# A change to a kernel

A Trainium2 kernel in raw Bass. Each change is traced through the code before it is run; then its result is given, and at the end why.

## The inputs

From the reference program:

~~~python
D_MODEL = 1024
BATCH = 1
SEQ = 2048
DEPTH = 2
DEC_BATCH = 1
DEC_SEQ = 64
PAST_LEN = 1024
CHUNK = 64
Q_BLOCK = 128
EPS = 1e-6
ROPE_BASE = 10000.0
MLA_HEADS = 8
QK_NOPE = 64
QK_ROPE = 32
V_HEAD = 64
Q_LORA = 384
KV_LORA = 256
M_HEADS = 4
M_DK = 64
M_DV = 128
G_HEADS = 8
G_DK = 128
G_DV = 128
CONV_W = 4
MIX_A = MLA_HEADS * V_HEAD + M_HEADS * M_DV
MIX_C = G_HEADS * G_DV
G_CONV_CH = 2 * G_HEADS * G_DK + G_HEADS * G_DV
IN_A_SIZES = (Q_LORA, KV_LORA, QK_ROPE, M_HEADS * M_DK, M_HEADS * M_DK, M_HEADS * M_DV,
              M_HEADS, M_HEADS, M_HEADS * M_DV, MIX_A)
IN_C_SIZES = (G_CONV_CH, G_HEADS, G_HEADS, MIX_C)
IN_A_DIM = sum(IN_A_SIZES)
IN_C_DIM = sum(IN_C_SIZES)
kernel_name = 'hybrid_mla_mlstm_gdn_stream_step'
~~~

The reference program's inputs, by name, type and shape:

~~~text
x_prompt: float32 [1, 2048, 1024]
x_sample: float32 [1, 64, 1024]
c_prompt: float32 [1, 1024]
c_sample: float32 [1, 1024]
cache_kv_latent: float32 [1, 1024, 256]
cache_k_rope: float32 [1, 1024, 32]
state_mlstm_C: float32 [1, 4, 64, 128]
state_mlstm_n: float32 [1, 4, 64]
state_mlstm_m: float32 [1, 4]
state_gdn_S: float32 [1, 8, 128, 128]
state_gdn_conv: float32 [1, 3, 3072]
a_w_ada: float32 [1024, 3072]
a_b_ada: float32 [3072]
a_g_norm: float32 [1024]
a_w_in: float32 [1024, 3240]
a_g_q_a: float32 [384]
a_w_q_b: float32 [384, 8, 96]
a_g_kv_a: float32 [256]
a_w_kv_b: float32 [256, 8, 128]
a_b_i: float32 [4]
a_b_f: float32 [4]
a_g_out: float32 [4, 128]
a_w_out: float32 [1024, 1024]
c_w_ada: float32 [1024, 3072]
c_b_ada: float32 [3072]
c_g_norm: float32 [1024]
c_w_in: float32 [1024, 4112]
c_w_conv: float32 [4, 3072]
c_a_log: float32 [8]
c_dt_bias: float32 [8]
c_g_out: float32 [128]
c_w_out: float32 [1024, 1024]
g_final: float32 [1024]
~~~

## The kernel

This version passes the check below. Parts that the changes do not touch are left out, as marked.

~~~python
from contextlib import ExitStack
import concourse.bass as bass
from concourse import mybir
F32 = mybir.dt.float32
ALU = mybir.AluOpType
ACT = mybir.ActivationFunctionType
AXX = mybir.AxisListType.X
P = 128
D = 1024
SEQ = 2048
DEC = 64
PAST = 1024
KD = D // P
NT = SEQ // P
NP = PAST // P
TS = NT
# ... lines 17 to 21 left out
GH, GD, GC = 8, 128, 3072
# ... lines 23 to 27 left out
PROMPT, SAMPLE = 0, 1
# ... lines 29 to 31 left out
def rows(t):
    return DEC if isinstance(t, int) and t == TS else P
class Chain:
    def __init__(self, eng, sem, per_round=0):
        self.eng, self.sem, self.n, self.base, self.k = eng, sem, per_round, 0, 0
# ... lines 37 to 67 left out
    def rows(self, pe, j):
        nc = self.nc
        pe.wait_ge(self.w_in[j], 16)
        for k in range(KD):
            for q in (2 * j, 2 * j + 1):
                mm = nc.tensor.matmul(self.ps_row[32 * q:32 * q + 2, :], self.K["silu_c"][:, k:16:KD],
                                      self.w[j][:, k, q % 2 * 512:(q % 2 + 1) * 512],
                                      start=(k == 0), stop=(k == KD - 1))
        mm.then_inc(self.row_done, 1)
# ... lines 77 to 96 left out
class Past:
    def __init__(self, nc, ctx, K):
# ... lines 99 to 110 left out
        (self.w_in, self.c_in, self.turned, self.turned_out, self.v_done, self.v_out, self.k_done, self.k_out,
         self.st_v, self.st_k, self.own) = (nc.alloc_semaphore("b_" + n) for n in (
# ... lines 113 to 126 left out
        nc, ident, pst = self.nc, self.K["consts"][:, 0, :], self.pst[t % 2]
# ... lines 128 to 160 left out
        cols = slice(t * P, (t + 1) * P)
# ... lines 162 to 169 left out
        cols = slice(t * P, (t + 1) * P)
# ... lines 171 to 174 left out
def setup(nc, io, sc, K):
    with ExitStack() as ctx:
        def sb(name, shape):
            return ctx.enter_context(nc.sbuf_tensor(name, shape, F32))
# ... lines 179 to 184 left out
        past = Past(nc, ctx, K)
        consts_in, vec_in, bcast_in, cols_done, cols_out, silu_t, silu_done, own, zeroed, zero_set, pad_stored, first_in = (
            nc.alloc_semaphore(f"p0_{n}") for n in
            ("consts_in", "vec_in", "bcast_in", "cols_done", "cols_out", "silu_t", "silu_done", "own", "zeroed",
             "zero_set", "pad_stored", "first_in"))
# ... lines 190 to 253 left out
            nc.vector.tensor_copy(K["cols"][:, :], ps_vec[:, 0:83]).then_inc(cols_out, 1)
# ... lines 255 to 288 left out
        for dst, c0 in ((wk, 0), (wv, DN)):
# ... lines 290 to 293 left out
def project_a(nc, io, sc, K):
    with ExitStack() as ctx:
        def sb(name, shape):
            return ctx.enter_context(nc.sbuf_tensor("a_" + name, shape, F32))
# ... lines 298 to 308 left out
        hT = [sb(f"hT{u}", [P, KD, P]) for u in range(2)]
# ... lines 310 to 327 left out
        pst = [ctx.enter_context(nc.psum_tensor(f"a_pst{i}", [P, 4, P], F32)) for i in range(2)]
        psp = [ctx.enter_context(nc.psum_tensor(f"a_psp{i}", [P, 512], F32)) for i in range(2)]
        bank = [ctx.enter_context(nc.psum_tensor(f"a_bank{i}", [P, 512], F32)) for i in range(4)]
# ... lines 331 to 333 left out
        x_in = [sem(f"x_in{u}") for u in range(2)]
        x_squared, x_mean, x_rstd, x_scaled, xT_done, hT_done = (
            sem(n) for n in ("x_squared", "x_mean", "x_rstd", "x_scaled", "xT_done", "hT_done"))
# ... lines 337 to 343 left out
        freed = [sem(f"freed{b}") for b in range(4)]
# ... lines 345 to 358 left out
        ident = K["consts"][:, 0, :]
# ... lines 360 to 433 left out
        def _(pe):
# ... lines 435 to 446 left out
            def proj(t, u, name, c0, w):
                n = rows(t)
                o, done = claim(name, t)
                weights, at = columns(c0)
# ... lines 451 to 454 left out
            def proj_two(t, u, one, two):
                banks = [(*claim(name, t), c0, w) for name, c0, w in (one, two)]
                for k in range(KD):
                    for b, (o, done, c0, w) in enumerate(banks):
                        weights, at = columns(c0)
# ... lines 460 to 532 left out
        def _(act):
# ... lines 534 to 541 left out
            def turned_x(t, u):
                n = rows(t)
                s = PROMPT if n == P else SAMPLE
                for k in range(KD):
                    if k % 4 == 0:
                        act.wait_ge(xT_done, 2 * t + 1 + k // 4)
                    ins = nc.scalar.activation(hT[u][:, k, :n], pst[k // 4][:, k % 4, :n], ACT.Identity,
# ... lines 549 to 557 left out
            def body(t, u, i, nxt):
# ... lines 559 to 562 left out
                for name, src, width, col in (("qa", qa, QL, 0), ("ckr", ckr, KVL, 1)):
                    b, c = slot(name, t)
                    act.wait_ge(freed[b], c)
                    ins = nc.scalar.activation(junk[:n, 0:width], src[:n, 0:width], ACT.Square,
# ... lines 567 to 610 left out
        def _(dve):
# ... lines 612 to 625 left out
            def body(t, u, i, nxt):
# ... lines 627 to 667 left out
                x1, x2 = qf[:n, :, DN:DN + 16], qf[:n, :, DN + 16:]
# ... lines 669 to 692 left out
                if n == P:
                    o, free = take("ada", t)
                    dve.wait_ge(ada_in[u], 64 * (i + 1))
                    for g in range(2):
                        ins = nc.vector.tensor_tensor(b_ada[u][:, g * P:(g + 1) * P], o[32 * g:32 * g + 2, 0:P],
# ... lines 698 to 700 left out
def attend(nc, io, sc, K):
    with ExitStack() as ctx:
        def sb(name, shape):
            return ctx.enter_context(nc.sbuf_tensor("c_" + name, shape, F32))
        def sem(name):
            return nc.alloc_semaphore("c_" + name)
        MASKED = DQ + 1
# ... lines 708 to 720 left out
        ps = ctx.enter_context(nc.psum_tensor("c_ps", [P, SEQ], F32))
        pst = [ctx.enter_context(nc.psum_tensor(f"c_pst{i}", [P, 4, P], F32)) for i in range(2)]
# ... lines 723 to 733 left out
        turned_out = [sem(f"turned_out{b}") for b in range(2)]
        o_full, oT_out, o_back, o_out, den_own = (
            sem(n) for n in ("o_full", "oT_out", "o_back", "o_out", "den_own"))
        stored = [sem(f"stored{u}") for u in range(2)]
# ... lines 738 to 751 left out
        tiles = {t: -(-keys[t] // P) for t in order}
# ... lines 753 to 811 left out
        ident, diag = K["consts"][:, 0, :], K["consts"][:, 4, :]
# ... lines 813 to 817 left out
        def _(sp):
# ... lines 819 to 843 left out
        def _(pool):
# ... lines 845 to 850 left out
            for g in range(4):
                blocks = groups_kT[g][DQ:MASKED, :, :].rearrange("p h (b n) -> p h b n", n=P)
# ... lines 853 to 883 left out
        def _(pe):
# ... lines 885 to 999 left out
        def _(act):
# ... lines 1001 to 1045 left out
        def _(dve):
# ... lines 1047 to 1094 left out
            for s in STEPS:
# ... lines 1096 to 1114 left out
                for k, t in enumerate(order):
# ... lines 1116 to 1126 left out
                    if k >= 2:
                        dve.wait_ge(stored[u], 16 * (k // 2))
# ... lines 1129 to 1134 left out
def mlstm(nc, io, sc, K):
    with ExitStack() as ctx:
        def sb(name, shape):
            return ctx.enter_context(nc.sbuf_tensor("m_" + name, shape, F32))
        def sem(name):
            return nc.alloc_semaphore("m_" + name)
        TILES = NT + 1
# ... lines 1142 to 1159 left out
        bank = [ctx.enter_context(nc.psum_tensor(f"m_bank{i}", [P, 512], F32)) for i in range(8)]
        filled = [sem(f"filled{b}") for b in range(8)]
        freed = [sem(f"freed{b}") for b in range(8)]
# ... lines 1163 to 1169 left out
        ident, negm = (K["consts"][:, CONST_NAMES.index(n), :] for n in ("ident", "neg"))
# ... lines 1171 to 1173 left out
        for t in range(TILES + 1):
            now, behind, ahead = t < TILES, t > 0, t + 1 < TILES
# ... lines 1176 to 1187 left out
        def claim(pe, name, t):
            b = BANK[name]
            if count[name, t] > 1:
                pe.wait_ge(freed[b], count[name, t] - 1)
            return bank[b], filled[b]
        def done(eng, name, t):
            eng.wait_ge(filled[BANK[name]], count[name, t])
# ... lines 1195 to 1197 left out
        def used(eng, name, t):
            eng.wait_ge(freed[BANK[name]], count[name, t])
# ... lines 1200 to 1209 left out
        def _(sp):
# ... lines 1211 to 1216 left out
            def store(t):
                n = rows(t)
                sp.wait_ge(x1_ready, t + 1)
                sp.dma_start(sc["x1"][t * P:t * P + n, :], xo[t % 2][:n, :]).then_inc(x1_stored[t % 2], 16)
            def store_state(s):
                pre, last = "ps"[s], (NT - 1, TS)[s]
                used(sp, "C", last)
                with nc.allow_non_contiguous_dma(reason="normalisers and maxima, 256 values"):
# ... lines 1225 to 1228 left out
                    sp.dma_start(io[pre + "_m"], mend[0:1, last, :]).then_inc(out_stored, 16)
# ... lines 1230 to 1256 left out
        def _(pool):
# ... lines 1258 to 1262 left out
        def _(pe):
# ... lines 1264 to 1316 left out
            def project_two():
# ... lines 1318 to 1320 left out
                for k in range(KD):
                    for half, (o, fill) in enumerate(banks):
                        mm = nc.tensor.matmul(o[64 * half:64 * half + 64, :], mixT[:, k, :DEC], w_out[:, k, half * 512:(half + 1) * 512],
# ... lines 1324 to 1380 left out
        def _(act):
            def turned(t):
# ... lines 1383 to 1386 left out
                nc.scalar.activation(qT[:, :, :n], by_head(o[:, 0:2 * P], n), ACT.Copy)
                nc.scalar.activation(kT[:, :, :n], by_head(o[:, 2 * P:], n), ACT.Copy, scale=MK ** -0.5).then_inc(free, 1)
            def weights(t):
                n = rows(t)
                used(act, "D", t)
                for h in range(MH):
                    ins = nc.scalar.activation(e[:n, h, :n], e[:n, h, :n], ACT.Exp, bias=w[:n, t, h:h + 1])
                ins.then_inc(e_ready, 1)
            def turned_qw(t):
                o, free = take(act, "qwT", t)
                nc.scalar.activation(qwT[:, :, :rows(t)], by_head(o[:, 0:2 * P], rows(t)), ACT.Copy).then_inc(free, 1)
            def turned_mix(t):
# ... lines 1399 to 1401 left out
                for half in range(2):
                    o, free = take(act, f"mixT{half}", t)
                    nc.scalar.activation(mixT[:, 4 * half:4 * half + 4, :n], by_head(o[:, :], n), ACT.Copy).then_inc(free, 1)
            turned(0)
            weights(0)
            turned(1)
            turned_qw(0)
            for t in range(TILES):
                if t + 1 < TILES:
                    weights(t + 1)
# ... lines 1412 to 1417 left out
        def _(dve):
            ch = Chain(dve, own)
            def mask(t):
                n = rows(t)
                o, free = take(dve, "D", t)
                ins = nc.vector.tensor_tensor(e[:n, :, :n], by_head(o[:n, :], n),
                                              negm[:n, :n].unsqueeze(1).broadcast_to([n, MH, n]), ALU.add)
                ins.then_inc(free, 1)
# ... lines 1426 to 1445 left out
            def residual(t, half):
                n, u, s, v = rows(t), t % RING, which(t), t % 2
                c = slice(half * 512, (half + 1) * 512)
# ... lines 1449 to 1451 left out
                lanes = slice(64, 128) if t == TS and half else slice(0, n)
                nc.vector.tensor_tensor(xo[v][:n, c], o[lanes, :], gate[:n, s, c], ALU.mult).then_inc(free, 1)
                used(dve, f"y{half}", t)
                ins = nc.vector.tensor_tensor(xo[v][:n, c], xo[v][:n, c], x[u][:n, c], ALU.add)
                if half == 0:
                    ch.link(ins)
                else:
                    ins.then_inc(x1_ready, 1)
# ... lines 1460 to 1511 left out
            residual(TS, 0)
            residual(TS, 1)
def project_c(nc, io, sc, K):
    with ExitStack() as ctx:
        def sb(name, shape):
            return ctx.enter_context(nc.sbuf_tensor("d_" + name, shape, F32))
        def sem(name):
            return nc.alloc_semaphore("d_" + name)
        NB = GC // P
        W = 4 * P
# ... lines 1522 to 1528 stand in the diff
        hT = [sb(f"hT{u}", [P, KD, W]) for u in range(2)]
        past = [sb(f"past{s}", [P, 3, NB]) for s in range(2)]
        prow = sb("prow", [3 * NB, P])
        mrow = sb("mrow", [32, P])
        xb = [sb(f"xb{u}", [P, 3 + W]) for u in range(2)]
        cv = sb("cv", [P, W])
        sl = [sb(f"sl{u}", [P, W]) for u in range(2)]
        junk = sb("junk", [P, P])
        ts = [sb(f"ts{u}", [P, 4, P]) for u in range(2)]
        tz = sb("tz", [P, 352])
        zo = sb("zo", [P, 352])
        pst = [ctx.enter_context(nc.psum_tensor(f"d_pst{i}", [P, 4, P], F32)) for i in range(2)]
        bank = [ctx.enter_context(nc.psum_tensor(f"d_bank{i}", [P, 512], F32)) for i in range(3)]
        tok = [ctx.enter_context(nc.psum_tensor(f"d_tok{i}", [P, 4, P], F32)) for i in range(2)]
        psc = ctx.enter_context(nc.psum_tensor("d_psc", [P, 512], F32))
        filled = [sem(f"filled{b}") for b in range(3)]
        freed = [sem(f"freed{b}") for b in range(3)]
        turned = [sem(f"turned{b}") for b in range(2)]
        turned_out = [sem(f"turned_out{b}") for b in range(2)]
        (past_in, pastT, past_set, past_zero, wconv_half, x_squared, x_mean, x_rstd, x_scaled, xT_done, hT_done) = (
            sem(n) for n in ("past_in", "pastT", "past_set", "past_zero", "wconv_half", "x_squared", "x_mean", "x_rstd",
                             "x_scaled", "xT_done", "hT_done"))
        act_own, mod_set = sem("act_own"), sem("mod_set")
        (headed, tailed, convolved, tanhed, silu_done, z_tanh, own) = (
            sem(n) for n in ("headed", "tailed", "convolved", "tanhed", "silu_done", "z_tanh", "own"))
        tailT, tail_out, tail_stored = sem("tailT"), sem("tail_out"), sem("tail_stored")
        x_in, x_late = ([sem(f"{n}{u}") for u in range(AHEAD)] for n in ("x_in", "x_late"))
        st_t = [sem(f"st_t{u}") for u in range(2)]
        st_s = [sem(f"st_s{u}") for u in range(2)]
        st_z = sem("st_z")
        ident = K["consts"][:, 0, :]
        parts = [(c, c + 4 * P) for c in range(W_EARLY, GC, 4 * P)] + [(GC, W_C)]
        def weights(k, c0, c1):
# ... lines 1562 to 1608 stand in the diff
        xs_items = [w for w in work if w.kind == "x"]
        norms = [w for w in work if w.kind == "norm"]
        zs = [w for w in work if w.kind == "z"]
        banked = [w for w in work if w.kind in ("block", "z")]
        def gate_columns(w):
            c0, c1 = THIRDS[w.b]
            skip = AB if w.b == 0 else 0
            return skip, slice(c0 + skip - AB, c1 - AB), c1 - c0 - skip
        def gate_pieces(w):
            skip, _, m = gate_columns(w)
            if w.n == P:
                return [(slice(0, P), slice(skip, skip + m), slice(0, m))]
            half = (skip + m) // 2
            return [(slice(0, 64), slice(skip, half), slice(0, half - skip)), (slice(64, 128), slice(0, half), slice(half - skip, m))]
        for group in (blocks, turns, xs_items, norms, zs):
            for k, w in enumerate(group):
                w.k = k
        for k, w in enumerate(banked):
            w.bank, w.held = k % 3, k // 3 + 1
        wide = [w for w in turns if w.a < 2 * GH]
        tokens = [w for w in turns if w.a >= GH]
# ... lines 1630 to 1653 stand in the diff
                    row = ROUNDS[w.r][w.a] * P
                    sp.wait_ge(freed[w.bank], w.held)
                    _, cols, m = gate_columns(w)
# ... lines 1657 to 1677 stand in the diff
            nc.gpsimd.memset(past[PROMPT][:, :, :], 0.0).then_inc(past_zero, 1)
            pool.wait_ge(past_zero, 1)
            for w in work:
                if w.kind == "norm":
# ... lines 1682 to 1701 stand in the diff
            pe.wait_ge(past_in, 48)
# ... lines 1703 to 1709 stand in the diff
                    if w.held > 1:
# ... lines 1711 to 1716 stand in the diff
                            pe.wait_ge(hT_done, 2 * w.k - 1 + k // 4)
                        mm = nc.tensor.transpose(pst[k // 4][:, k % 4, :n], xn[w.k % 2][:n, k * P:(k + 1) * P], ident[:n, :n])
                        if k % 4 == 3:
                            mm.then_inc(xT_done, 1)
                elif w.kind == "block":
# ... lines 1722 to 1731 stand in the diff
                        for lane, a0, a1 in parts_of:
                            mm = nc.tensor.matmul(o[lane:lane + n, 0:a1 - a0], hT[w.r % 2][:, k, w.a * P:w.a * P + n],
                                                  weights(k, GC + a0, GC + a1), start=(k == 0), stop=(k == KD - 1))
                    mm.then_inc(filled[w.bank], 1)
                elif w.kind == "turn":
                    if w.a >= GH:
                        u = w.v % 2
# ... lines 1739 to 1753 stand in the diff
            def load_w(*which):
                for j in which:
                    c0, c1 = parts[j]
                    act.dma_start(w_in[:, :, c0 - W_EARLY:c1 - W_EARLY], io["c_w_in"][:, c0:c1].rearrange("(k p) n -> p k n", p=P)).then_inc(w_sem[j], 16)
# ... lines 1758 to 1777 stand in the diff
                        if k % 4 == 0:
                            act.wait_ge(xT_done, 2 * w.k + 1 + k // 4)
                        ins = nc.scalar.activation(hT[w.r % 2][:, k, w.a * P:w.a * P + n], pst[k // 4][:, k % 4, :n],
                                                   ACT.Identity, bias=K["shift"][:, 1, k, s:s + 1],
                                                   scale=K["scale"][:, 1, k, s:s + 1])
                        if k % 4 == 3:
                            ins.then_inc(hT_done, 1)
                elif w.kind == "block":
                    u = w.k % 2
                    act.wait_ge(filled[w.bank], w.held)
# ... lines 1788 to 1794 stand in the diff
                elif w.kind == "z":
                    act.wait_ge(filled[w.bank], w.held)
# ... lines 1797 to 1802 stand in the diff
                elif w.kind == "turn" and w.a >= GH:
# ... lines 1804 to 1815 stand in the diff
                    tails += 1
# ... lines 1817 to 1823 stand in the diff
        def _(dve):
            ch = Chain(dve, own)
            nc.vector.tensor_scalar(K["wconv"][:, :], K["wconv"][:, :], 0.5, None, ALU.mult).then_inc(wconv_half, 1)
            dve.wait_ge(pastT, 1)
            mt = psc[:, 128:160].rearrange("p (s b) -> p b s", s=2)
            nc.vector.tensor_copy(K["shift"][:, 1, :, :], mt[:, 0:8, :]).then_inc(mod_set, 1)
            nc.vector.scalar_tensor_tensor(K["scale"][:, 1, :, :], mt[:, 8:16, :], 1.0,
                                           K["cols"][:, 75:83].unsqueeze(2).broadcast_to([P, 8, 2]), ALU.add, ALU.mult).then_inc(mod_set, 1)
# ... lines 1832 to 1839 stand in the diff
                    nc.vector.tensor_scalar(xn[w.k % 2][:n, :], x[w.k % AHEAD][:n, :], xs[:n, 2:3], None, ALU.mult).then_inc(x_scaled, 1)
                elif w.kind == "block":
                    u = w.k % 2
                    if w.k >= 1:
                        dve.wait_ge(silu_done, w.k)
                    dve.wait_ge(headed, w.k + 1)
                    dve.wait_ge(freed[w.bank], w.held)
                    tap = [K["wconv"][:, j * NB + w.a:j * NB + w.a + 1] for j in range(CW)]
                    ch.link(nc.vector.tensor_scalar(cv[:, 0:w.w], xb[u][:, 0:w.w], tap[0], None, ALU.mult))
                    for j in range(1, CW):
                        ins = nc.vector.scalar_tensor_tensor(cv[:, 0:w.w], xb[u][:, j:j + w.w], tap[j],
                                                             cv[:, 0:w.w], ALU.mult, ALU.add)
                        if j < CW - 1:
                            ch.link(ins)
                    ins.then_inc(convolved, 1)
                    dve.wait_ge(tanhed, w.k + 1)
                    if w.k >= 2:
                        last = turns[w.k - 2]
# ... lines 1858 to 1867 stand in the diff
                        nc.vector.tensor_copy(K["abb"][:n, ROUNDS[w.r][w.a], :], bank[w.bank][:n, 0:AB])
                    ch.link(nc.vector.tensor_scalar(tz[:n, 0:m], tz[:n, 0:m], 1.0, 0.5, ALU.add, ALU.mult))
                    if w.k >= 1:
                        dve.wait_ge(st_z, 16 * w.k)
                    for lane, src, dst in gate_pieces(w):
                        ins = nc.vector.tensor_tensor(zo[:n, dst], bank[w.bank][lane, src], tz[:n, dst], ALU.mult)
                    ins.then_inc(freed[w.bank], 1)
class Solver:
    SQ, NB = 32, 4
    def __init__(self, nc, ctx, pre, batches, bufs):
        self.nc, self.pre, self.batches = nc, pre, batches
        flat = self.SQ * self.SQ + self.SQ
        def sb(name, shape):
            return ctx.enter_context(nc.sbuf_tensor(pre + name, shape, F32))
# ... lines 1882 to 1890 left out
    def tiles(self, k):
# ... lines 1892 to 1896 left out
    def loaded(self, k):
        return 16 * sum(len(self.batches[x]) for x in range(k % self.bufs, k + 1, self.bufs))
# ... lines 1899 to 1904 left out
    def stored(self, eng, k):
        eng.wait_ge(self.st_T, 16 * (k + 1))
        eng.wait_ge(self.st_TT, 16 * (k + 1))
    def turn(self, act, k):
# ... lines 1909 to 1912 left out
        self.nc.scalar.activation(self.TT[:n, :].rearrange("p (s i) -> p s i", i=s),
                                  self.T[k % self.bufs][:n, 0:1024].rearrange("p (i s) -> p s i", s=s), ACT.Copy).then_inc(self.TT_ready, 1)
# ... lines 1915 to 1921 left out
    def contract(self, n, out, left, right, i, c, j, last=None):
# ... lines 1923 to 1926 left out
        ins = nc.vector.tensor_reduce(out, w, AXX, ALU.add)
        if last is None:
            self.ch.link(ins)
        else:
            ins.then_inc(last, 1)
# ... lines 1932 to 1962 left out
def load_blocks(sp, sc, K, t, got):
# ... lines 1964 to 1967 left out
    for name, dst, places in (("g_TTd", TT, ((0, 0), (1, 1), (2, 2), (3, 3))), ("g_T", Tc, ((0, 0), (1, 1), (2, 0)))):
        for r, c in places:
            src = sc[name][t * 32 + r * GH:t * 32 + (r + 1) * GH, :].rearrange("h (s i) -> s h i", i=32)
            sp.dma_start(dst[r * 32:(r + 1) * 32, :, c * 32:(c + 1) * 32], src).then_inc(got, 16)
def load_kv(sp, sc, K, t, got):
    sp.dma_start(K["n_kv"][t % 2][:, :, :, :], sc["qkv"][t * P:(t + 1) * P, D:3 * D].rearrange(
        "p (j h d) -> p j h d", j=2, d=P)).then_inc(got, 16)
def local(nc, io, sc, K):
    with ExitStack() as ctx:
        def sb(name, shape):
            return ctx.enter_context(nc.sbuf_tensor("l_" + name, shape, F32))
# ... lines 1979 to 1981 left out
        TILES = NT + 1
# ... lines 1983 to 1986 left out
        u16 = sb("u16", [P, NT + 1, 2 * GH])
        soft = sb("soft", [P, NT + 1, 2 * GH])
        lr = sb("lr", [P, NT + 1, GH])
        lb = sb("lb", [P, NT + 1, GH])
        Gc = sb("Gc", [P, NT + 1, GH])
        ea = sb("ea", [P, GH])
        bank = [ctx.enter_context(nc.psum_tensor(f"l_bank{i}", [P, 512], F32)) for i in range(8)]
        filled = [sem(f"filled{b}") for b in range(8)]
        freed = [sem(f"freed{b}") for b in range(8)]
# ... lines 1996 to 1999 left out
        const = {name: K["consts"][:, j, :] for j, name in enumerate(CONST_NAMES)}
# ... lines 2001 to 2004 left out
        order.append(("qq", TILES - 1))
        use = {key: k for k, key in enumerate(order)}
        def claim(pe, name, i):
            k = use[name, i]
            if k >= 8:
                pe.wait_ge(freed[k % 8], k // 8)
            return bank[k % 8], filled[k % 8]
        def done(eng, name, i):
            k = use[name, i]
            eng.wait_ge(filled[k % 8], k // 8 + 1)
        def take(eng, name, i):
            done(eng, name, i)
            return bank[use[name, i] % 8], freed[use[name, i] % 8]
        def used(eng, name, i):
            k = use[name, i]
            eng.wait_ge(freed[k % 8], k // 8 + 1)
        def heads(c):
            return slice(4 * c, 4 * c + 4)
        def view(o, m=P):
            return o[:, :].rearrange("p (h m) -> p h m", m=m)
        def quarter(r):
            return slice(r * 32, (r + 1) * 32)
        block = ctx.enter_context(nc.Block())
        @block.sync
        def _(sp):
            def load(t):
# ... lines 2031 to 2034 left out
                sp.dma_start(kT[v][:, :, :], sc["g_kT"][t]).then_inc(kT_in[v], 16)
                sp.dma_start(qT[v][:, :, :], sc["g_qT"][t]).then_inc(qT_in[v], 16)
# ... lines 2037 to 2049 left out
            for t in range(TILES):
# ... lines 2051 to 2070 left out
                if t == 15:
                    sp.dma_start(K["n_kT"][0][:, :, :], sc["g_kT"][0]).then_inc(next_in, 16)
# ... lines 2073 to 2083 left out
        def _(pe):
# ... lines 2085 to 2123 left out
        def _(act):
# ... lines 2125 to 2138 left out
            def decays(t):
                m = M[t % 2]
                for c in GR:
# ... lines 2142 to 2145 left out
                    for h in range(4):
                        ins = nc.scalar.activation(m[:, 4 * c + h, :], o[:, h * P:(h + 1) * P], ACT.Relu, scale=-1.0,
                                                   bias=Gc[:, t, 4 * c + h:4 * c + h + 1])
                    ins.then_inc(free, 1)
                for c in GR:
                    used(act, f"E{c}", t)
                    for h in range(4 * c, 4 * c + 4):
                        ins = nc.scalar.activation(m[:, h, :], m[:, h, :], ACT.Exp, scale=-1.0, bias=lb[:, t, h:h + 1])
                    ins.then_inc(decayed, 1)
# ... lines 2155 to 2163 left out
        def _(pool):
# ... lines 2165 to 2173 left out
        def _(dve):
# ... lines 2175 to 2185 left out
            nc.vector.memset(gg[DEC:P, TS, :], 0.0).then_inc(par_d, 1)
            dve.wait_ge(par_d, 3)
            o, _ = take(dve, "sums", 0)
# ... lines 2189 to 2219 left out
def recur(nc, io, sc, K):
    with ExitStack() as ctx:
        def sb(name, shape):
            return ctx.enter_context(nc.sbuf_tensor("r_" + name, shape, F32))
# ... lines 2224 to 2226 left out
        TILES = NT + 1
# ... lines 2228 to 2233 left out
        S = [sb("S0", [P, GH, P]), K["S_sample"]]
# ... lines 2235 to 2245 left out
        bank = [ctx.enter_context(nc.psum_tensor(f"r_bank{i}", [P, 512], F32)) for i in range(8)]
        filled = [sem(f"filled{b}") for b in range(8)]
        freed = [sem(f"freed{b}") for b in range(8)]
        kT_in, qT_in, lv_in, aT_in, kv_in, z_in, x_in = (
# ... lines 2250 to 2255 left out
        ident = K["consts"][:, 0, :]
# ... lines 2257 to 2273 left out
        def claim(pe, name, t):
            b = BANK[name]
            if count[name, t] > 1:
                pe.wait_ge(freed[b], count[name, t] - 1)
# ... lines 2278 to 2281 left out
        def done(eng, name, t):
            eng.wait_ge(filled[BANK[name]], count[name, t])
# ... lines 2284 to 2304 left out
        def _(sp):
# ... lines 2306 to 2322 left out
            def load_x(t):
                u, n = t % 2, rows(t)
                sp.dma_start(x[u][:n, :], sc["x1"][t * P:t * P + n, :]).then_inc(x_in[u], 16)
            def store_y(t):
                n = rows(t)
                sp.wait_ge(y_ready, t + 1)
                dst = io["ys"] if t == TS else io["y"][t * P:(t + 1) * P, :]
# ... lines 2330 to 2371 left out
        def _(pe):
# ... lines 2373 to 2492 left out
        def _(act):
# ... lines 2494 to 2503 left out
            def couple32(t):
# ... lines 2505 to 2507 left out
                for r, q in PAIRS:
                    ins = nc.scalar.activation(Xe[quarter(q), :, :], narrow(o)[quarter(q)], ACT.Copy)
# ... lines 2510 to 2555 left out
        def _(pool):
# ... lines 2557 to 2596 left out
        def _(dve):
# ... lines 2598 to 2615 left out
            def join32(t):
                o, free = take(dve, "T32", t)
                for r, q in PAIRS:
                    ins = nc.vector.tensor_copy(TT[t % 2][quarter(r), :, quarter(q)], narrow(o)[quarter(r)])
# ... lines 2620 to 2687 left out
        io[name] = io[name][0]
# ... lines 2689 to 2692 left out
        sc = {"ym": scratch("ym", (T, S_W)), "v": scratch("v", (T, H * DV)), "kT": scratch("kT", (DQ, H, T)),
              "qT": scratch("qT", (DQ, H, T)), "pv": scratch("pv", (PAST, H * DV)),
              "pkT": scratch("pkT", (DQ, H, PAST)), "x1": scratch("x1", (T, D)),
              "mix": scratch("mix", (T, D)), "qkv": scratch("qkv", (SEQ + P, GC)), "z": scratch("z", (T, D)), "gate": scratch("gate", (2, D)), "ada": scratch("ada", (2, 3 * D)),
              "g_T": scratch("g_T", ((NT + 1) * 32, 1024)), "g_TTd": scratch("g_TTd", ((NT + 1) * 32, 1024))}
# ... lines 2698 to 2753 left out
def kernel(**inputs):
# ... lines 2755 to 2758 left out
    arrays, io = {}, {}
    consts, cs = shape_tables()
    for name, a in [(n, inputs[n]) for n in INPUTS] + [("consts", consts), ("cos_sin", cs)]:
        a = _np.ascontiguousarray(a)
        arrays[f"in_{name}"] = a
        io[name] = nc.dram_tensor(f"in_{name}", a.shape, mybir.dt.from_np(a.dtype), kind="ExternalInput").ap()
    for name, shape in OUTPUTS:
        io[name] = nc.dram_tensor(f"out_{name}", shape, F32, kind="ExternalOutput").ap()
# ... lines 2767 to 2769 left out
~~~

## The check

Each version is built for the chip and then run in the instruction-level simulator with its race detector on. The run must end, and the outputs must be finite and agree with the reference within bounds. A version can fail by a data race, a semaphore race, a deadlock, NaN or inf, wrong values, a read of memory that it has not written, or a refusal by the build. The simulator fills memory that was never written with NaN and refuses most reads of bytes that still belong to an earlier tile. The race detector takes semaphore waits and drains, with what follows from them, as order. Queue order serves between TensorE's matmuls and transposes, except in the row-tile case below; on another engine it does not order a compute instruction's write after an earlier compute instruction's read, whatever the distance. It also counts as data races, when nothing orders them, two engines on one PSUM bank and 32-partition quadrant, reads included; two matmuls from different row tiles of one tiling mode into one bank and quadrant; and two Pool instructions in which different Q7 cores both read or both write the same 16 partitions, the cores being counted from each operand's start partition. A wait on an engine's compute instruction covers its earlier compute instructions. Most reads of SBUF or PSUM bytes last written under another tensor's name are refused, padding included.

## Change 1, to the kernel above

~~~diff
--- before.py
+++ after.py
@@ -1522,7 +1522,7 @@
         AB = 2 * GH
         THIRDS = [(0, 352), (352, 696), (696, AB + D)]
         w_in = sb("w_in", [P, KD, W_C - W_EARLY])
-        AHEAD, FEW = 3, 5
+        AHEAD = 3
         x = [sb(f"x{u}", [P, D]) for u in range(AHEAD)]
         xn = [sb(f"xn{u}", [P, D]) for u in range(2)]
         xs = sb("xs", [P, 3])
@@ -1562,47 +1562,49 @@
             return early_w[c0 // 512][:, k, c0 % 512:c0 % 512 + c1 - c0] if c1 <= W_EARLY else w_in[:, k, c0 - W_EARLY:c1 - W_EARLY]
         early_w = w_early(K)
         w_sem = [sem(f"w_in{j}") for j in range(len(parts))]
-        ROUNDS = [[TS]] + [list(range(r, r + 4)) for r in range(0, NT, 4)]
+        ROUNDS = [[0, 1, 2], [3, 4, 5], [6, 7, 8], [9, 10, 11, TS], [12, 13, 14, 15]]
         xtiles = [t for r in ROUNDS for t in r]
         class Item:
             def __init__(self, kind, r, a=0, b=0):
                 self.kind, self.r, self.a, self.b = kind, r, a, b
-                self.n = DEC if r == 0 else P
-                self.tiles = len(ROUNDS[r]) if r is not None else 0
-                self.w = self.n * self.tiles
-        work, late = [Item("norm", 0), Item("norm", 1, 0), Item("x", 0)], []
+                if kind in ("norm", "x", "z"):
+                    self.tile = ROUNDS[r][a]
+                    self.n = rows(self.tile)
+                else:
+                    self.prompt = [t for t in ROUNDS[r] if t != TS]
+                    self.mixed = TS in ROUNDS[r]
+                    self.wp = P * len(self.prompt)
+                    self.w = self.wp + (3 + DEC if self.mixed else 0)
+                    self.cols = self.wp + (DEC if self.mixed else 0)
+                    self.dmas = 32 if self.mixed else 16
+            def places(self):
+                found = [(t, P, j, j * P) for j, t in enumerate(self.prompt)]
+                return found + ([(TS, DEC, len(self.prompt), self.wp + 3)] if self.mixed else [])
+        MIX = [TS in r for r in ROUNDS].index(True)
+        work, late = [Item("norm", 0, 0), Item("norm", 0, 1), Item("x", 0, 0), Item("norm", 0, 2), Item("x", 0, 1), Item("x", 0, 2)], []
         def put_block(r, b):
             turn = Item("turn", r, b)
             turn.block = Item("block", r, b)
             work.append(turn.block)
             late.append(turn)
-            while len(late) > (2 if r <= 1 else 1):
+            while len(late) > 2:
                 work.append(late.pop(0))
-        for j in range(4):
-            if j < 3:
-                work.append(Item("norm", 1, j + 1))
-            put_block(0, j)
-            work.append(Item("x", 1, j))
         rest = []
-        for r in range(1, len(ROUNDS)):
-            for q in (0, 1) if r == 1 else (r,):
-                rest += [Item("z", q, j, third) for j in range(len(ROUNDS[q])) for third in range(3)]
+        for r in range(len(ROUNDS)):
+            rest += [Item("z", r, j, third) for j in range(len(ROUNDS[r])) for third in range(3)]
+            ahead = len(ROUNDS[r + 1]) if r + 1 < len(ROUNDS) else 0
             for b in range(NB):
                 put_block(r, b)
-                if r == 1 and b + 4 < NB:
-                    put_block(0, b + 4)
-                starts, ends = (range(19, 23), range(20, 24)) if r == 1 else (range(3, 19, 5), range(5, 21, 5))
-                if r + 1 < len(ROUNDS) and b in ends:
-                    work.append(Item("x", r + 1, ends.index(b)))
-                if r + 1 < len(ROUNDS) and b in starts:
-                    work.append(Item("norm", r + 1, starts.index(b)))
-                if b % 2 == 1 and (r > 1 or b > 8):
+                if b in range(5, 21, 5)[:ahead]:
+                    work.append(Item("x", r + 1, range(5, 21, 5).index(b)))
+                if b in range(3, 19, 5)[:ahead]:
+                    work.append(Item("norm", r + 1, range(3, 19, 5).index(b)))
+                if b % 2 == 1 and (r > 0 or b > 4) and rest:
                     work.append(rest.pop(0))
-                if r == 1 and b == 22:
-                    work.append(Item("tails", 0))
-            if r == 1 or r == len(ROUNDS) - 1:
-                work += rest
-                rest = []
+                if r == MIX + 1 and b == 2:
+                    work.append(Item("tails", MIX))
+            work += rest
+            rest = []
         work += late + [Item("tails", len(ROUNDS) - 1)]
         blocks = [w for w in work if w.kind == "block"]
         turns = [w for w in work if w.kind == "turn"]
@@ -1630,24 +1632,20 @@
         for k, w in enumerate(tokens):
             w.v = k
         for w in wide:
-            w.stored = sum(1 for y in wide if y.k % 2 == w.k % 2 and y.k <= w.k)
+            w.stored = sum(y.dmas for y in wide if y.k % 2 == w.k % 2 and y.k <= w.k)
         rounds_x = {r: sum(len(ROUNDS[y]) for y in range(r + 1)) for r in range(len(ROUNDS))}
         block = ctx.enter_context(nc.Block())
         def load_x(eng, k):
             t, u = xtiles[k], k % AHEAD
-            eng.dma_start(x[u][:rows(t), :], sc["x1"][t * P:t * P + rows(t), :]).then_inc((x_in if k < FEW else x_late)[u], 16)
+            eng.dma_start(x[u][:rows(t), :], sc["x1"][t * P:t * P + rows(t), :]).then_inc((x_in if k < AHEAD else x_late)[u], 16)
         def x_loaded(eng, k):
-            same = [j for j in range(len(xtiles)) if j % AHEAD == k % AHEAD and j <= k and (j < FEW) == (k < FEW)]
-            eng.wait_ge((x_in if k < FEW else x_late)[k % AHEAD], 16 * len(same))
+            eng.wait_ge((x_in if k < AHEAD else x_late)[k % AHEAD], 16 * max(k // AHEAD, 1))
         @block.sync
         def _(sp):
             sp.dma_start(prow[:, :], io["state_gdn_conv"].rearrange("j (b p) -> (j b) p", p=P)).then_inc(past_in, 16)
             for s in range(2):
                 sp.dma_start(mrow[16 * s:16 * s + 16, :], sc["ada"][s, 0:2 * D].rearrange("(b p) -> b p", p=P)).then_inc(past_in, 16)
             for k in range(AHEAD):
-                load_x(sp, k)
-            for k in range(AHEAD, FEW):
-                sp.wait_ge(x_scaled, k - AHEAD + 1)
                 load_x(sp, k)
             for w in work:
                 if w.kind == "z":
@@ -1657,21 +1655,26 @@
                     sp.dma_start(sc["z"][row:row + w.n, cols], zo[:w.n, 0:m]).then_inc(st_z, 16)
                 if w.kind != "turn":
                     continue
-                t0 = ROUNDS[w.r][0]
+                t0, m = w.prompt[0], len(w.prompt)
                 if w.a < 2 * GH:
                     u = w.k % 2
                     sp.wait_ge(silu_done, w.k + 1)
-                    dst = sc["g_qT" if w.a < GH else "g_kT"][t0:t0 + w.tiles, :, w.a % GH, 0:w.n]
-                    sp.dma_start(dst.rearrange("j c n -> c j n"),
-                                 sl[u][:, 0:w.w].rearrange("c (j n) -> c j n", n=w.n)).then_inc(st_s[u], 16)
+                    name = "g_qT" if w.a < GH else "g_kT"
+                    sp.dma_start(sc[name][t0:t0 + m, :, w.a % GH, :].rearrange("j c n -> c j n"),
+                                 sl[u][:, 0:w.wp].rearrange("c (j n) -> c j n", n=P)).then_inc(st_s[u], 16)
+                    if w.mixed:
+                        sp.dma_start(sc[name][TS, :, w.a % GH, 0:DEC], sl[u][:, w.wp + 3:w.w]).then_inc(st_s[u], 16)
                 if w.a >= GH:
                     u = w.v % 2
                     sp.wait_ge(turned_out[u], w.v // 2 + 1)
-                    dst = sc["qkv"][t0 * P:t0 * P + w.w, w.a * P:(w.a + 1) * P]
-                    sp.dma_start(dst.rearrange("(j p) c -> p j c", p=w.n), ts[u][:w.n, 0:w.tiles, :]).then_inc(st_t[u], 16)
+                    cols = slice(w.a * P, (w.a + 1) * P)
+                    sp.dma_start(sc["qkv"][t0 * P:t0 * P + w.wp, cols].rearrange("(j p) c -> p j c", p=P),
+                                 ts[u][:, 0:m, :]).then_inc(st_t[u], 16)
+                    if w.mixed:
+                        sp.dma_start(sc["qkv"][SEQ:SEQ + DEC, cols], ts[u][:DEC, m, :]).then_inc(st_t[u], 16)
             for u in range(2):
-                sp.wait_ge(st_t[u], 16 * len(tokens[u::2]))
-                sp.wait_ge(st_s[u], 16 * sum(1 for w in wide if w.k % 2 == u))
+                sp.wait_ge(st_t[u], sum(w.dmas for w in tokens[u::2]))
+                sp.wait_ge(st_s[u], sum(w.dmas for w in wide if w.k % 2 == u))
             sp.wait_ge(st_z, 16 * len(zs))
         @block.gpsimd
         def _(pool):
@@ -1682,20 +1685,27 @@
                     n = w.n
                     pool.wait_ge(x_mean, w.k + 1)
                     nc.gpsimd.tensor_tensor(xs[:n, 2:3], xs[:n, 1:2], K["expo"][:n, 0:1], ALU.pow).then_inc(x_rstd, 1)
-                    if FEW <= w.k + AHEAD < len(xtiles):
+                    if w.k + AHEAD < len(xtiles):
                         pool.wait_ge(x_scaled, w.k + 1)
                         load_x(pool, w.k + AHEAD)
                 elif w.kind == "block":
                     u = w.k % 2
                     if w.k >= 2:
                         pool.wait_ge(convolved, w.k - 1)
-                    if w.a == 0 and w.r == 0:
-                        pool.wait_ge(past_set, 1)
-                    ends = past[SAMPLE if w.r == 0 else PROMPT][:, :, w.a]
-                    nc.gpsimd.tensor_copy(xb[u][:, 0:3], ends).then_inc(headed, 1)
+                    ends = [(past[PROMPT][:, :, w.a], 0, w.wp)]
+                    if w.mixed:
+                        if w.a == 0:
+                            pool.wait_ge(past_set, 1)
+                        pool.wait_ge(silu_done, w.k - 1)
+                        ends.append((past[SAMPLE][:, :, w.a], w.wp + 3, w.w))
+                    for end, first, _ in ends:
+                        ins = nc.gpsimd.tensor_copy(xb[u][:, first:first + 3], end)
+                    ins.then_inc(headed, 1)
                     pool.wait_ge(freed[w.bank], w.held)
                     pool.wait_ge(headed, w.k + 1)
-                    nc.gpsimd.tensor_copy(ends, xb[u][:, w.w:w.w + 3]).then_inc(tailed, 1)
+                    for end, _, last in ends:
+                        ins = nc.gpsimd.tensor_copy(end, xb[u][:, last:last + 3])
+                    ins.then_inc(tailed, 1)
                     pool.wait_ge(tailed, w.k + 1)
         @block.tensor
         def _(pe):
@@ -1703,7 +1713,6 @@
             nc.tensor.transpose(psc[:, 128:160], mrow[:, :], ident[0:32, 0:32])
             nc.tensor.transpose(psc[:, 0:3 * NB], prow[:, :], ident[0:3 * NB, 0:3 * NB]).then_inc(pastT, 1)
             for w in work:
-                n = w.n
                 if w.kind in ("block", "z"):
                     if w.r == 0 and (w.kind == "z" or w.a * P >= W_EARLY):
                         pe.wait_ge(w_sem[(w.a * P - W_EARLY) // (4 * P) if w.kind == "block" else -1], 16)
@@ -1711,6 +1720,7 @@
                         pe.wait_ge(freed[w.bank], w.held - 1)
                     o = bank[w.bank]
                 if w.kind == "x":
+                    n = w.n
                     pe.wait_ge(x_scaled, w.k + 1)
                     for k in range(KD):
                         if k % 4 == 0 and w.k > 0:
@@ -1722,10 +1732,11 @@
                     if w.a == 0:
                         pe.wait_ge(hT_done, 2 * rounds_x[w.r])
                     for k in range(KD):
-                        mm = nc.tensor.matmul(o[:, 0:w.w], weights(k, w.a * P, (w.a + 1) * P), hT[w.r % 2][:, k, 0:w.w],
+                        mm = nc.tensor.matmul(o[:, 0:w.cols], weights(k, w.a * P, (w.a + 1) * P), hT[w.r % 2][:, k, 0:w.cols],
                                               start=(k == 0), stop=(k == KD - 1))
                     mm.then_inc(filled[w.bank], 1)
                 elif w.kind == "z":
+                    n = w.n
                     c0, c1 = THIRDS[w.b]
                     parts_of = ((0, c0, c1),) if n == P else ((0, c0, (c0 + c1) // 2), (64, (c0 + c1) // 2, c1))
                     for k in range(KD):
@@ -1739,15 +1750,15 @@
                         pe.wait_ge(silu_done, w.k + 1)
                         if w.v >= 2:
                             pe.wait_ge(turned_out[u], w.v // 2)
-                        for j in range(w.tiles):
-                            mm = nc.tensor.transpose(tok[u][:n, j, :], sl[w.k % 2][:, j * n:(j + 1) * n], ident)
+                        for _, n, j, c in w.places():
+                            mm = nc.tensor.transpose(tok[u][:n, j, :], sl[w.k % 2][:, c:c + n], ident)
                         mm.then_inc(turned[u], 1)
                 elif w.kind == "tails":
                     pe.wait_ge(past_set, 1)
-                    pe.wait_ge(tailed, 1 + max(b.k for b in blocks if (b.r == 0) == (w.r == 0)))
-                    if w.r > 0:
+                    pe.wait_ge(tailed, 1 + max(b.k for b in blocks if b.r == w.r))
+                    if w.r != MIX:
                         pe.wait_ge(tail_out, 1)
-                    nc.tensor.transpose(psc[0:3 * NB, 0:P], past[SAMPLE if w.r == 0 else PROMPT][:, :, :].rearrange("p j b -> p (j b)"),
+                    nc.tensor.transpose(psc[0:3 * NB, 0:P], past[SAMPLE if w.r == MIX else PROMPT][:, :, :].rearrange("p j b -> p (j b)"),
                                         ident).then_inc(tailT, 1)
         @block.scalar
         def _(act):
@@ -1758,20 +1769,21 @@
             ch = Chain(act, act_own)
             tails = 0
             for w in work:
-                n = w.n
                 if w.kind == "norm":
+                    n = w.n
                     if w.k > 0:
                         act.wait_ge(x_mean, w.k)
                     if w.k > 1:
                         act.wait_ge(xT_done, 2 * (w.k - 1))
                     x_loaded(act, w.k)
-                    if w.k == FEW - 1:
+                    if w.k == AHEAD - 1:
                         load_w(*range(len(parts)))
                     nc.scalar.activation(xn[w.k % 2][:n, :], x[w.k % AHEAD][:n, :], ACT.Square, scale=float(D) ** -0.5,
                                          accum_out=xs[:n, 0:1]).then_inc(x_squared, 1)
                     act.wait_ge(x_squared, w.k + 1)
                 elif w.kind == "x":
-                    s = SAMPLE if w.r == 0 else PROMPT
+                    n = w.n
+                    s = SAMPLE if w.tile == TS else PROMPT
                     if w.k == 0:
                         act.wait_ge(mod_set, 2)
                     for k in range(KD):
@@ -1788,7 +1800,10 @@
                     if w.k >= 2:
                         act.wait_ge(silu_done, w.k - 1)
                         act.wait_ge(tailed, w.k - 1)
-                    nc.scalar.activation(xb[u][:, 3:3 + w.w], bank[w.bank][:, 0:w.w], ACT.Copy).then_inc(freed[w.bank], 1)
+                    ins = nc.scalar.activation(xb[u][:, 3:3 + w.wp], bank[w.bank][:, 0:w.wp], ACT.Copy)
+                    if w.mixed:
+                        ins = nc.scalar.activation(xb[u][:, w.wp + 6:w.w + 3], bank[w.bank][:, w.wp:w.cols], ACT.Copy)
+                    ins.then_inc(freed[w.bank], 1)
                     act.wait_ge(convolved, w.k + 1)
                     act.wait_ge(tailed, w.k + 1)
                     nc.scalar.activation(xb[u][:, 3:3 + w.w], cv[:, 0:w.w], ACT.Tanh).then_inc(tanhed, 1)
@@ -1797,6 +1812,7 @@
                     if w.k >= 1:
                         z = zs[w.k - 1]
                         act.wait_ge(freed[z.bank], z.held)
+                    n = w.n
                     for lane, src, dst in gate_pieces(w):
                         ins = nc.scalar.activation(tz[:n, dst], bank[w.bank][lane, src], ACT.Tanh, scale=0.5)
                     ins.then_inc(z_tanh, 1)
@@ -1804,12 +1820,15 @@
                     u = w.v % 2
                     act.wait_ge(turned[u], w.v // 2 + 1)
                     if w.a < 2 * GH:
-                        for j in range(w.tiles):
-                            t = ROUNDS[w.r][j]
+                        for t, n, j, _ in w.places():
                             ch.link(nc.scalar.activation(junk[:n, :], tok[u][:n, j, :], ACT.Square, accum_out=K["ss"][:n, t, w.a - GH:w.a - GH + 1]))
                     if w.v >= 2:
-                        act.wait_ge(st_t[u], 16 * (w.v // 2))
-                    nc.scalar.activation(ts[u][:n, 0:w.tiles, :], tok[u][:n, 0:w.tiles, :], ACT.Copy).then_inc(turned_out[u], 1)
+                        act.wait_ge(st_t[u], sum(y.dmas for y in tokens[u:w.v:2]))
+                    m = len(w.prompt)
+                    ins = nc.scalar.activation(ts[u][:, 0:m, :], tok[u][:, 0:m, :], ACT.Copy)
+                    if w.mixed:
+                        ins = nc.scalar.activation(ts[u][:DEC, m, :], tok[u][:DEC, m, :], ACT.Copy)
+                    ins.then_inc(turned_out[u], 1)
                 elif w.kind == "tails":
                     if tails:
                         act.wait_ge(tail_stored, 16)
@@ -1817,7 +1836,7 @@
                     act.wait_ge(tailT, tails)
                     nc.scalar.activation(prow[:, :], psc[0:3 * NB, 0:P], ACT.Copy).then_inc(tail_out, 1)
                     act.wait_ge(tail_out, tails)
-                    out = io["s_conv" if w.r == 0 else "p_conv"]
+                    out = io["s_conv" if w.r == MIX else "p_conv"]
                     act.dma_start(out.rearrange("j (b p) -> (j b) p", p=P), prow[:, :]).then_inc(tail_stored, 16)
             act.wait_ge(tail_stored, 32)
         @block.vector
@@ -1832,8 +1851,8 @@
             nc.vector.tensor_copy(past[SAMPLE][:, :, :], psc[:, 0:3 * NB].rearrange("p (j b) -> p j b", b=NB)).then_inc(past_set, 1)
             dve.wait_ge(wconv_half, 1)
             for w in work:
-                n = w.n
                 if w.kind == "norm":
+                    n = w.n
                     dve.wait_ge(x_squared, w.k + 1)
                     nc.vector.tensor_scalar(xs[:n, 1:2], xs[:n, 0:1], EPS, None, ALU.add).then_inc(x_mean, 1)
                     dve.wait_ge(x_rstd, w.k + 1)
@@ -1858,10 +1877,11 @@
                         if last.a >= GH:
                             dve.wait_ge(turned[last.v % 2], last.v // 2 + 1)
                         if last.a < 2 * GH:
-                            dve.wait_ge(st_s[u], 16 * last.stored)
+                            dve.wait_ge(st_s[u], last.stored)
                     nc.vector.scalar_tensor_tensor(sl[u][:, 0:w.w], xb[u][:, 3:3 + w.w], 1.0, cv[:, 0:w.w],
                                                    ALU.add, ALU.mult).then_inc(silu_done, 1)
                 elif w.kind == "z":
+                    n = w.n
                     skip, _, m = gate_columns(w)
                     dve.wait_ge(z_tanh, w.k + 1)
                     if w.b == 0:
~~~

### Trace

1. Hunks in order, all in `project_c`.
 - `FEW` goes, leaving `AHEAD = 3`.
 - `ROUNDS` puts TS in round 3. `Item` gains `tile`, `prompt`, `mixed`, `wp`, `cols`, `dmas`, `places`, and `w` is redefined. The work list is rebuilt.
 - `w.stored` counts DMA increments. `load_x`/`x_loaded` split `x_in` from `x_late` at 3.
 - Sync: two stores per mixed turn on `st_s`/`st_t`, and new final totals.
 - Pool: two heads and two tails per mixed block, and a `silu_done` wait.
 - PE: `w.cols` columns, transposes through `places()`, tails keyed on `MIX`.
 - ACT: early `load_w`, SAMPLE chosen by tile, split copies, `st_t` sums. DVE: `last.stored`.

2. Names. `norm`, `x` and `z` items get `n`. `block`, `turn` and `tails` do not, and every `n = w.n` now sits in one of the first three branches. `gate_pieces` takes only z items, and the PE turn takes `n` from `places()`. No `w.tiles` or `FEW` remains.

3. Mixed geometry: wp = 384, w = 384+3+64 = 451, cols = 448. `xb` is 515 wide.
 - Head at 0:3, prompt at 3:387, sample head at 387:390, sample at `w.wp + 6:w.w + 3` = 390:454.
 - Output column 387 reads xb 387..390, which is three history values and the first sample. `places()` gives TS column 387, so it agrees.
 - Tails are xb[384:387] (last prompt values) and xb[451:454] (last sample values).
 - Columns 384..386 of `cv` and `sl` mix the two sequences. They are finite, and the stores take 0:384 and 387:451 while the transposes take the same ranges. Nothing consumes the seam.

4. Can the sample head be overwritten or raced? Pool writes xb[387:390] in block k. Block k-2 wrote it in `ACT.Tanh` and DVE read it in the silu. `pool.wait_ge(silu_done, w.k - 1)` covers silu k-2, which itself followed `tanhed`. ACT's copies for block k skip 387:390. Its tanh covers them, but only after `convolved` and `tailed` reach k+1. DVE reads after `headed` k+1, placed on the second copy, and a wait on that compute instruction covers the engine's earlier compute instructions. At k=72, the first mixed block, block 70 was 384 wide and ended at 387. At k=96 the width is 512: ACT's copy waits for silu and tail 94, so it is ordered.

5. Histories. `past[PROMPT]` is zeroed and waited on, then each tail write feeds the next round's head with `tailed` waited on. `past[SAMPLE]` is read only in round 3, with `past_set` waited on at a=0. Its head read precedes its tail write through `pool.wait_ge(headed, w.k + 1)`. All these Pool operands start at partition 0, so each core stays on its own partitions.

6. x loads. xtiles is 0..11, TS, 12..15, making 17. k=0..2 wait for 16 on `x_in`. k=3 waits for 16 on `x_late[0]`, k=6 for 32, k=16 for 16·5 = 80 on `x_late[1]`, whose loads are 4, 7, 10, 13, 16: five. Pool issues k+3 after `x_scaled` k+1, which follows both reads of that buffer. The start order norm0, norm1, x0, norm2, x1, x2 makes norm2's `xT_done` 2 reachable from x0.

7. Is `hT[r % 2]` overwritten early? x items of round r+1 come at b = 5, 10, 15, 20 of round r. Round r-1's blocks and z items were all placed before, because `work += rest` now runs each round. ACT writes after `xT_done`, raised by transposes behind those matmuls. TensorE completes matmuls in program order, as the Trainium skill's TensorE page states. Round 3 writes columns 0:448 and the matmul reads 0:448. `hT_done` targets are 6, 12, 18, 26, 34, all from earlier items.

8. Weights. All round 0 blocks and z items wait on their `w_sem` part. Round 1 follows on PE, so no round skips them. ACT issues `load_w` at norm 2, before any block.

9. Turn delay: block k+2 precedes turn k in every round. DVE's silu k+2 waits for `turned` of turn k if that turn has `a >= GH`. PE reaches it after block k+2's matmul, whose bank was released by the bank item three places earlier. From v = 2 on PE also waits for ACT's token turn v-2, which is turn k-2 or an earlier one; turn k-2 sits after block k. For wide turns DVE waits for `last.stored`. SP stores turn k after `silu_done` k+1 and after turns and z items that precede block k+2. No cycle appears. Example k=2: SP needs `silu_done` 3 and turns 0 and 1, both free of block 4.

10. Store counts. A mixed turn issues two DMAs on one semaphore, so could a partial count pass? `tokens[u:w.v:2]` sums every earlier token of that parity at 16 or 32, and `stored` sums inclusively. Both waits ask for the full issued total. The next store is issued only after `turned_out` or `silu_done`, themselves behind those waits. `turns[w.k - 2]` matches block k-2, because `late` is one FIFO. When `last` is a v block, its wide predecessor was already waited on at a=16 or 17. The final waits use the same sums.

11. PSUM. Mixed block: ACT reads 0:384 then 384:448, and `freed` rises on the second. Mixed turn: four transposes fill one `tok` bank. ACT copies [:, 0:3] and [:64, 3], both written, and releases on the last. PE waits for `turned_out` before refilling. The z of TS keeps its two 64-partition lanes, now at hT columns 384:448, with the same operand starts as before.

12. z order. Round 0 has 9 items and pops at b=5..23. Rounds 1 and 2 have 9 with 12 places. Rounds 3 and 4 have 12 with 12 places. The first z follows block a=0 of its round, hence its `hT_done`. `st_z` counts per z, unchanged.

13. Tails. `Item("tails", MIX)` stands in round 4 after b=2. PE waits for `tailed` 96, and block 95 is the last mixed one. Round 4 waits for 120 and `tail_out` 1. `prow` is rewritten after `tail_stored` 16. Outputs go to `s_conv` then `p_conv`, 32 in all.

14. DRAM. `g_qT`/`g_kT` at TS cover 0:64, and `qkv` rows 2048:2112, the same bytes as before. Pieces j of the prompt round cover t0..t0+m-1. The readers' padding lines are left out, but the set of written bytes is unchanged.

15. Weighing. Buffers keep their sizes, so space does not grow. The riskiest new access is Pool's sample head at xb[387:390], inside ACT's former tanh range; `pool.wait_ge(silu_done, w.k - 1)` closes it. Next is the doubled DMA count, closed by the `dmas` sums. The printed lines show no failure, so a pass is forecast.

Verdict before the run: it passes the check (chance of passing: 88 in 100).

### Result

The version passed the check. It also gave the right result on a Trainium2 chip.

## Why change 1 passed

A near version failed with a data race:

~~~text
RaceCondition: Single-core race (core 0)
WRITE(d_xb0) without proper synchronization with prior op READ(d_xb0) which is DVE instruction #1940, but this WRITE is only synchronized with DVE instructions through #1939.
Prior Instruction I-17954 : DVE TensorScalarPtr wait:S[d_turned0]>=24 out=[dt.float32@d_sl0_set:[[512, 128], [1, 451]]] in=[dt.float32@d_xb0_set+3:[[515, 128], [1, 451]], 1, dt.float32@d_cv_set:[[512, 128], [1, 451]]] op0=AluOpType.add reverse0=False op1=AluOpType.mult reverse1=False apply_transpose=False is_tensor_scalar_addr=False is_scalar_tensor_tensor=True is_tensor_tensor_scan=False negate_second_output=False  update:S[d_silu_done]++1
[cut]
~~~

From that version to this one:

~~~diff
--- before.py
+++ after.py
@@ -1697,4 +1697,5 @@
                         if w.a == 0:
                             pool.wait_ge(past_set, 1)
+                        pool.wait_ge(silu_done, w.k - 1)
                         ends.append((past[SAMPLE][:, :, w.a], w.wp + 3, w.w))
                     for end, first, _ in ends:
~~~

The delicate place is the second head. In a mixed block wp = 384 and w = 451, so Pool writes xb[387:390] in the middle of the range that DVE reads as `xb[u][:, 3:3 + w.w]`, 3:454. The prompt head at 0:3 lies outside that range, so the wait on `convolved` suffices for it.

`pool.wait_ge(silu_done, w.k - 1)` orders the new write after the silu of block k-2. Without it, `pool.wait_ge(convolved, w.k - 1)` reaches only the last convolution operation.

The near version lacks just that line. Its message names the DVE read of `d_xb0_set+3`, 451 wide, updating `d_silu_done`, as instruction #1940, while the write is synchronized only through #1939. `d_turned0` >= 24 fits turn 70 (v = 46), so the reader is block 72's silu. The writer is not printed; likely it is Pool's sample head of block 74. Block 72 itself met no such conflict: block 70's silu stopped at column 387.

The deciding rule is the check's: the race detector takes semaphore waits and drains as order, and Pool's write and DVE's read are on different engines, so only a wait that covers the silu orders them. The passing version also gave the right result on the chip.

The trace in hindsight. The forecast was right. Step 4 decided it, naming xb[387:390], the silu read and the closing wait.

Some details were off. Step 5, "`past[SAMPLE]` is read only in round 3": PE's `tails` transpose also reads it, in round 4, after `tailed` 96. Step 7, "x items of round r+1 come at b = 5, 10, 15, 20": with three tiles ahead, in rounds 0 and 1, only 5, 10 and 15. Step 8, "All round 0 blocks and z items wait on their `w_sem` part": blocks with `w.a * P` below `W_EARLY` do not; they read `early_w`. Step 12, round 0 "pops at b=5..23": nine items are gone at b = 21, the tenth place being empty.

The pass settles the simulator's view of the doubled store counts in step 10 and the order in step 9. Step 14 left the readers unseen.

To carry over. When a second segment is packed into a reused buffer, check whether its header write falls inside the range that the previous user's last reader covers, since a wait that guarded a header at the buffer's start may stop one instruction short.
